# A change to a kernel

A Trainium2 kernel in Tile. Each change is traced through the code before it is run; then its result is given, and at the end why.

## The inputs

From the reference program:

~~~python
D_MODEL = 2048
BATCH = 1
SEQ = 256
DEPTH = 1
DEC_BATCH = 8
DEC_SEQ = 1
PAST_LEN = 2048
PAGE_SIZE = 128
HGRN_WIDTH = D_MODEL // 2
HGRN_HEAD_DIM = 128
HGRN_HEADS = HGRN_WIDTH // HGRN_HEAD_DIM
HGRN_CHUNK = 16
S5_WIDTH = D_MODEL - HGRN_WIDTH
S5_GROUP = 16
S5_GROUPS = S5_WIDTH // S5_GROUP
S5_STATE = 64
FFN_HIDDEN = -(-8 * D_MODEL // (3 * 256)) * 256
IN_PROJ_WIDTH = 4 * HGRN_WIDTH + S5_WIDTH + 2 * D_MODEL
RMS_EPS = 1e-6
kernel_name = 'hgrn2_s5_gated_hybrid_step'
_drawn_inputs = setup_inputs
def setup_inputs(seed: int = 0) -> dict:
    key = jax.random.key(seed)
    ks = jax.random.split(key, 26)
    nrm = jax.random.normal
    L, D, hw, sw = DEPTH, D_MODEL, HGRN_WIDTH, S5_WIDTH
    G, N, P = S5_GROUPS, S5_STATE, S5_GROUP
    inp = {}
    inp['x_prompt'] = nrm(ks[0], (BATCH, SEQ, D), jnp.float32)
    inp['x_sample'] = nrm(ks[1], (DEC_BATCH, DEC_SEQ, D), jnp.float32)
    inp['state_hgrn'] = 0.3 * nrm(ks[2], (L, DEC_BATCH, HGRN_HEADS, HGRN_HEAD_DIM, HGRN_HEAD_DIM), jnp.float32)
    inp['state_s5_re'] = 0.1 * nrm(ks[3], (L, DEC_BATCH, G, N), jnp.float32)
    inp['state_s5_im'] = 0.1 * nrm(ks[4], (L, DEC_BATCH, G, N), jnp.float32)
    inp['lb_logits'] = 0.1 * nrm(ks[5], (L + 1, hw), jnp.float32)
    inp['norm1_g'] = 1.0 + 0.02 * nrm(ks[6], (L, D), jnp.float32)
    inp['w_in'] = nrm(ks[7], (L, D, IN_PROJ_WIDTH), jnp.float32) * D ** -0.5
    inp['hgrn_norm_g'] = 1.0 + 0.02 * nrm(ks[8], (L, hw), jnp.float32)
    inp['s5_lam_re'] = -0.5 + 0.01 * nrm(ks[9], (L, G, N), jnp.float32)
    inp['s5_lam_im'] = (math.pi * jnp.arange(N, dtype=jnp.float32))[None, None, :] + 0.01 * nrm(ks[10], (L, G, N), jnp.float32)
    inp['s5_log_dt'] = jax.random.uniform(ks[11], (L, G), jnp.float32, math.log(1e-3), math.log(1e-1))
    inp['s5_B_re'] = nrm(ks[12], (L, G, N, P), jnp.float32) * (2 * P) ** -0.5
    inp['s5_B_im'] = nrm(ks[13], (L, G, N, P), jnp.float32) * (2 * P) ** -0.5
    inp['s5_C_re'] = nrm(ks[14], (L, G, P, N), jnp.float32) * N ** -0.5
    inp['s5_C_im'] = nrm(ks[15], (L, G, P, N), jnp.float32) * N ** -0.5
    inp['s5_D'] = nrm(ks[16], (L, sw), jnp.float32)
    inp['w_s5_glu'] = nrm(ks[17], (L, sw, 2 * sw), jnp.float32) * sw ** -0.5
    inp['w_proj_a'] = nrm(ks[18], (L, hw, D), jnp.float32) * hw ** -0.5
    inp['w_proj_b'] = nrm(ks[19], (L, sw, D), jnp.float32) * sw ** -0.5
    inp['w_out'] = nrm(ks[20], (L, D, D), jnp.float32) * D ** -0.5
    inp['norm2_g'] = 1.0 + 0.02 * nrm(ks[21], (L, D), jnp.float32)
    inp['w_ffn_up'] = nrm(ks[22], (L, D, 2 * FFN_HIDDEN), jnp.float32) * D ** -0.5
    inp['w_ffn_down'] = nrm(ks[23], (L, FFN_HIDDEN, D), jnp.float32) * FFN_HIDDEN ** -0.5
    inp['final_norm_g'] = 1.0 + 0.02 * nrm(ks[24], (D,), jnp.float32)
    return inp
def setup_inputs(seed=0):
    import zlib
    import numpy as np
    out = dict(_drawn_inputs(seed))
    spreads = {}
    factors = {'hgrn_norm_g': 8.0,
     's5_lam_re': 4.736,
     's5_C_re': 2.929,
     's5_C_im': 2.877,
     'norm2_g': 3.941,
     'final_norm_g': 2.819}
    for name, (base, spread) in spreads.items():
        noise = np.random.default_rng([zlib.crc32(name.encode()), seed]).standard_normal(out[name].shape)
        drawn = base * np.exp(spread * noise) if base else spread * noise
        out[name] = jnp.asarray(drawn.astype(out[name].dtype))
    for name, factor in factors.items():
        out[name] = (out[name] * factor).astype(out[name].dtype)
    return out
~~~

## The kernel

This version passes the check below. Parts that the changes do not touch are left out, as marked.

~~~python
import math
from contextlib import ExitStack
import concourse.bass as bass
import concourse.tile as tile
from concourse import mybir
from concourse._compat import with_exitstack
from concourse.masks import make_identity
F32 = mybir.dt.float32
F32R = mybir.dt.float32r
I32 = mybir.dt.int32
AF = mybir.ActivationFunctionType
ALU = mybir.AluOpType
MUL, ADD, SUB = ALU.mult, ALU.add, ALU.subtract
PSUM = bass.MemoryType.PSUM
DRAM = bass.MemoryType.DRAM
P = 128
D = 2048
NP = 256
NS = 8
NT = NP + NS
KD = D // P
HW = 1024
FF = 5632
NFF = FF // P
EPS = 1e-6
UK = 4
UN = 256
DEBUG = True
NRAW = 4
NSPL = 3
LATE = 130.0
SLACK = 0.0
AHEAD = 2500.0
AHEAD_S5 = 2500.0
PA = 7
TURN = "u0 u1 h0 u2 u3 h1 b0 h2 b1 h3 b2 b3 b4 b5 b6 b7".split()
def bc(ap, axis, n):
    shape = list(ap.shape)
    shape.insert(axis, n)
    return ap.unsqueeze(axis).broadcast_to(shape)
@with_exitstack
def hybrid_step(ctx: ExitStack, tc: tile.TileContext, x_prompt, x_sample, state_hgrn, state_s5_re,
# ... lines 43 to 47 left out
    PE, V, S, G = nc.tensor, nc.vector, nc.scalar, nc.gpsimd
    ctx.enter_context(tc.manual_schedule())
    clk = {"pe": 0.0, "v": 0.0, "a": 0.0, "g": 0.0, "q": 0.0}
    st = {"dma": 0, "split": 0, "mm": 0, "slot": 0, "cur": None, "table": None}
    wrote, read, rings, who = {}, {}, {}, {}
    def name_of(ap):
        t = ap.tensor
        n = t.name
        if n not in who:
            who[n] = None
            tag, meta = getattr(t, "tag", None), getattr(t, "tag_meta", None)
            bufs = getattr(meta, "bufs", None)
            if tag and bufs:
                ring = rings.setdefault(str(tag), [])
                ring.append(n)
# ... lines 63 to 66 left out
    def run(e, ns, out, ins, late=0.0):
# ... lines 68 to 70 left out
        for n in names:
            if not (e == "pe" and who[n] == "pe"):
                t = max(t, wrote.get(n, 0.0) + LATE)
        if who[o] != e:
# ... lines 75 to 85 left out
    def size(ap):
        n = 1
        for d in ap.shape[1:]:
            n *= d
        return n
    def tt(out, a, b, op):
        V.tensor_tensor(out, a, b, op=op)
        return run("v", 70 + 1.04 * size(out), out, (a, b))
    def stt(out, a, s, b, op0, op1):
        V.scalar_tensor_tensor(out, a, s, b, op0=op0, op1=op1)
        return run("v", 70 + 1.04 * size(out), out, (a, s, b))
    def ts(out, a, s1, s2=None, op0=MUL, op1=None):
        if op1 is None:
            V.tensor_scalar(out, a, s1, s2, op0=op0)
        else:
            V.tensor_scalar(out, a, s1, s2, op0=op0, op1=op1)
        return run("v", 70 + 0.6 * size(out), out, (a, s1, s2))
    def vcopy(out, a):
        V.tensor_copy(out, a)
        return run("v", 70 + 0.8 * size(out), out, (a,))
    def scan(out, a, b):
        V.tensor_tensor_scan(out, a, b, 0.0, op0=MUL, op1=ADD)
        return run("v", 70 + 1.04 * size(out), out, (a, b))
    def where(out, m, a):
        V.copy_predicated(out, m, a)
        return run("v", 70 + 1.04 * size(out), out, (out, m, a))
    def act(out, a, f=AF.Copy, **kw):
        S.activation(out, a, f, **kw)
        ns = 94 + 0.84 * size(out)
        if f not in (AF.Copy, AF.Square) and f != st["table"]:
            st["table"] = f
            ns += 1283
        return run("a", ns, out, (a, kw.get("scale"), kw.get("bias")))
    def mm(out, lhsT, rhs, start, stop):
        PE.matmul(out, lhsT, rhs, start=start, stop=stop)
        m = lhsT.shape[-1]
        run("pe", max(24, 0.4 * size(rhs)) if m <= 32 else max(214, 1.7 * size(rhs)), out, (lhsT, rhs))
    def tp(out, a, idn):
        PE.transpose(out, a, idn)
        run("pe", 109, out, (a, idn))
    def gdma(out, a):
        G.dma_start(out, a)
        run("g", 1000, out, (a,), 2500)
    const = ctx.enter_context(tc.tile_pool(name="const", bufs=1))
    wraw_p = ctx.enter_context(tc.tile_pool(name="wraw", bufs=NRAW))
    whi_p = ctx.enter_context(tc.tile_pool(name="whi", bufs=NSPL))
    wlo_p = ctx.enter_context(tc.tile_pool(name="wlo", bufs=NSPL))
    xa = ctx.enter_context(tc.tile_pool(name="xa", bufs=1))
    dram = ctx.enter_context(tc.tile_pool(name="dram", bufs=1, space=DRAM))
    accp = ctx.enter_context(tc.tile_pool(name="acc", bufs=2, space=PSUM))
    psp = ctx.enter_context(tc.tile_pool(name="ps", bufs=1, space=PSUM))
    free = [0, 1, 2, 3]
    class Bank:
        def __init__(self):
            self.k = free.pop(0)
            self.t = psp.tile([P, 512], F32, tag=f"ps{self.k}", name=f"ps{self.k}")
        def done(self):
            free.append(self.k)
    def banks(n):
        return [Bank() for _ in range(n)]
    wl = []
    def wlist(w, k, cols):
        for c in cols:
            k0 = 0
            while k0 < k:
                n = min(UK, k - k0)
                wl.append(w[k0 * P:(k0 + n) * P, c:c + UN].rearrange("(c p) n -> p c n", p=P))
                k0 += n
# ... lines 154 to 172 left out
    def load_to(n):
        while st["dma"] < min(n, len(wl)):
            i = st["dma"]
            k = wl[i].shape[1]
            t = wraw_p.tile([P, UK, UN], F32, tag="raw", name="raw")
            nc.sync.dma_start(t[:, :k], wl[i])
            run("q", 350 * k, t, (), 2000)
            raws[i] = (t, k)
            st["dma"] += 1
    def split_to(n):
        while st["split"] < min(n, len(wl)):
            i = st["split"]
            t, k = raws.pop(i)
            hi = whi_p.tile([P, UK, UN], F32R, tag="hi", name="hi")
            lo = wlo_p.tile([P, UK, UN], F32R, tag="lo", name="lo")
            act(hi[:, :k], t[:, :k])
            tt(lo[:, :k], t[:, :k], hi[:, :k].bitcast(F32), SUB)
            his[i] = (hi, lo, k)
            st["split"] += 1
    tasks, evacs = [], []
    class Side:
        def __init__(self, gen, ahead=0.0):
            self.gen, self.ahead, self.at = gen, ahead, 0
            self.dep = self.done = 0.0
        def due(self):
            return self.at <= st["slot"] and self.dep <= clk["pe"] + SLACK
        def step(self):
            st["cur"], was = self, self.done
# ... lines 201 to 206 left out
            if n:
                self.dep = self.done
                if self.done == was:
                    self.at = st["slot"] + 1
            return True
    def Task(gen, ahead=AHEAD):
        tasks.append(Side(gen, ahead))
    def push_evac(r):
        if hasattr(r, "send"):
            evacs.append(Side(r))
    def evac_step(force=False):
        if not evacs or not (force or evacs[0].due()):
            return False
        if not evacs[0].step():
            evacs.pop(0)
        return True
    def flush():
        while evac_step(True):
            pass
    class X:
        def __init__(self, hi, lo, ready=0):
            self.hi, self.lo, self.ready, self.when = hi, lo, ready, {}
        def split(self, a, b, src, scale=None, eng=None):
            act(self.hi[:, a:b], src)
            yield 1
            self.upto(b, tt(self.lo[:, a:b], src, self.hi[:, a:b].bitcast(F32), SUB))
        def upto(self, b, when):
            for c in range(self.ready, b):
                self.when[c] = when
            self.ready = b
    def advance(hurry=False):
        st["slot"] += 1
        while evac_step():
            pass
        for t in list(tasks):
            while (hurry or t.due()) and (hurry or max(clk["v"], clk["a"]) <= clk["pe"] + t.ahead):
                if not t.step():
                    tasks.remove(t)
                    break
                if hurry:
                    break
    def run_until(cond):
        n = 0
        if DEBUG and not cond():
            import traceback
            print("hurry at", st["slot"], {k: round(v / 1e3) for k, v in clk.items()}, traceback.extract_stack()[-2].lineno)
        while not cond():
            advance(True)
            n += 1
            assert n < 5000, "the side tasks don't move"
    def finish_tasks():
        run_until(lambda: not tasks)
    def gemm(x, k, evac):
        acc = accp.tile([P, 2, 512], F32, tag="acc", name="acc")
        k0 = 0
        while k0 < k:
            i = st["mm"]
            load_to(i + NRAW + NSPL - 1)
            split_to(i + NSPL)
            advance_evacs()
            hi, lo, n = his.pop(i)
            while x.ready < k0 + n:
                if not evac_step(True):
                    run_until(lambda: evacs or x.ready >= k0 + n)
            t = max([wrote[name_of(w)] for w in (hi, lo)] + [x.when[k0 + n - 1]]) + LATE
            if k0 == 0:
                t = max(t, read.get(name_of(acc), 0.0))
            clk["pe"] = max(clk["pe"], t)
            for j in range(2):
                o = acc[:, j, :NT]
                for q in range(n):
                    s = slice(P * j, P * j + P)
                    PE.matmul(o, hi[:, q, s], x.hi[:, k0 + q], start=(k0 + q == 0), stop=False)
                    PE.matmul(o, hi[:, q, s], x.lo[:, k0 + q], start=False, stop=False)
                    PE.matmul(o, lo[:, q, s], x.hi[:, k0 + q], start=False, stop=(k0 + q == k - 1))
                clk["pe"] += 339 * n
                for w in (hi, lo):
                    read[name_of(w)] = clk["pe"]
                wrote[name_of(acc)] = clk["pe"]
                advance()
            k0 += n
            st["mm"] += 1
        st["ended"] = (evac, acc[:, :, :NT])
    def advance_evacs():
        if "ended" in st:
            evac, acc = st.pop("ended")
            push_evac(evac(acc))
    def drain():
        advance_evacs()
        flush()
    def flat(t):
        return t.rearrange("p a c -> p (a c)")
    ident = const.tile([P, P], F32, name="ident")
    make_identity(nc, ident)
    ones = const.tile([P, P], F32, name="ones")
    V.memset(ones, 1.0)
    epst = const.tile([P, 1], F32, name="epst")
    V.memset(epst, EPS)
    warm = const.tile([P, 1], F32, name="warm")
    act(warm, epst, AF.Sqrt)
    gvec = const.tile([P, 80], F32, name="gvec")
    lbt = const.tile([P, 8], F32, name="lbt")
    omlb = const.tile([P, 8], F32, name="omlb")
    sgb_d = dram.tile([8, P, 2, NT], F32, name="sgb_d")
    is_d = dram.tile([4, NS, 2 * P], F32, name="is_d")
    u_d = [dram.tile([2, 4, P, 72], F32, name=f"u_d{p}") for p in range(4)]
    h = X(xa.tile([P, KD, NT], F32R, tag="xh", name="h_hi"), xa.tile([P, KD, NT], F32R, tag="xl", name="h_lo"))
    def rsqrt_small(out, v, t):
        act(out, v, AF.Sqrt)
        V.reciprocal(out, out)
        tt(t, out, out, MUL)
        tt(t, t, v, MUL)
        ts(t, t, -0.5, 1.5, MUL, ADD)
        tt(out, out, t, MUL)
    blocks = [(0, P, x_prompt[0, 0:P]), (P, P, x_prompt[0, P:NP]), (NP, NS, x_sample[:, 0])]
    mix = ctx.enter_context(ExitStack())
    mixp = mix.enter_context(tc.tile_pool(name="mix", bufs=1))
    u_de = mixp.tile([P, 8, 4, 72], F32, name="u_de")
    oaf = mixp.tile([P, 8, NT], F32, name="oaf")
    startx = ctx.enter_context(ExitStack())
    sp = startx.enter_context(tc.tile_pool(name="start", bufs=1))
    xb = []
    for o, n, src in blocks:
        xb.append(sp.tile([n, D], F32, name=f"x{o}"))
    for b in (2, 0, 1):
        for q in range(2):
            nc.sync.dma_start(xb[b][:, q * 1024:(q + 1) * 1024], blocks[b][2][:, q * 1024:(q + 1) * 1024])
    gn = sp.tile([80, P], F32, name="gn")
    r0 = 0
    for a, n in ((norm1_g[0], 16), (norm2_g[0], 16), (final_norm_g, 16), (hgrn_norm_g[0], 8), (s5_D[0], 8)):
        nc.scalar.dma_start(gn[r0:r0 + n], a.rearrange("(c p) -> c p", p=P))
        r0 += n
    nc.scalar.dma_start(gn[64:80], lb_logits.rearrange("a (c p) -> (a c) p", p=P))
    load_to(NRAW)
    pg, = banks(1)
    tp(pg.t[:, :80], gn, ident[:80, :80])
    vcopy(gvec, pg.t[:, :80])
    pg.done()
    ss = sp.tile([P, 4], F32, name="ss")
    ss2 = sp.tile([P, 4], F32, name="ss2")
    V.memset(ss, 0.5)
    V.memset(ss2, 0.5)
    sq = sp.tile([P, 1024], F32, name="sq")
    sq2 = sp.tile([P, 1024], F32, name="sq2")
    for b in (2, 0, 1):
        n = blocks[b][1]
        act(sq[:n], xb[b][:, 0:1024], AF.Square, accum_out=ss[:n, b:b + 1])
        V.scalar_tensor_tensor(sq2[:n], xb[b][:, 1024:2048], 1.0, xb[b][:, 1024:2048], op0=MUL, op1=MUL,
                               accum_out=ss2[:n, b:b + 1])
    rs = sp.tile([P, 4], F32, name="rs")
    rt = sp.tile([P, 4], F32, name="rt")
    tt(ss, ss, ss2, ADD)
    ts(ss, ss, 1.0 / D, EPS, MUL, ADD)
    rsqrt_small(rs, ss, rt)
    dg = sp.tile([NS, NS], F32, name="dg")
    ts(dg, ident[:NS, :NS], rs[:NS, 2:3])
    for q in range(2):
        s = slice(1024 * q, 1024 * q + 1024)
        ts(xb[0][:, s], xb[0][:, s], rs[:, 0:1])
        if q:
            act(xb[1][:, s], xb[1][:, s], scale=rs[:, 1:2])
        else:
            ts(xb[1][:, s], xb[1][:, s], rs[:, 1:2])
    split_to(2)
    def h_evac():
        for c in range(KD):
            px, = banks(1)
            cc = slice(c * P, c * P + P)
            for b in range(2):
                tp(px.t[:, b * P:b * P + P], xb[b][:, cc], ident)
            mm(px.t[:, NP:NT], xb[2][:, cc], dg, True, True)
            act(h.hi[:, c], px.t[:, :NT], scale=gvec[:, c:c + 1])
            stt(h.lo[:, c], px.t[:, :NT], gvec[:, c:c + 1], h.hi[:, c].bitcast(F32), MUL, SUB)
            px.done()
            h.upto(c + 1, clk["v"])
            yield 0
    push_evac(h_evac())
    def lb_evac():
        lt = const.tile([P, 4, 8], F32, name="lt")
        tt(lt[:, 0], gvec[:, 64:72], gvec[:, 72:80], ALU.max)
        tt(lt[:, 1], gvec[:, 64:72], lt[:, 0], SUB)
        tt(lt[:, 2], gvec[:, 72:80], lt[:, 0], SUB)
        act(lt[:, 1:3], lt[:, 1:3], AF.Exp)
        yield 2
        tt(lt[:, 3], lt[:, 1], lt[:, 2], ADD)
        V.reciprocal(lt[:, 3], lt[:, 3])
        tt(lbt, lt[:, 1], lt[:, 3], MUL)
        ts(omlb, lbt, -1.0, 1.0, MUL, ADD)
    push_evac(lb_evac())
    g2, gf = gvec[:, 16:32], gvec[:, 32:48]
    hng, s5d = gvec[:, 48:56], gvec[:, 56:64]
    s5x = ctx.enter_context(ExitStack())
    s5p = s5x.enter_context(tc.tile_pool(name="s5", bufs=1, side="right"))
    s5t = s5x.enter_context(tc.tile_pool(name="s5t", bufs=2, side="right"))
    V.memset(u_de[:, :, 0:3, 64:72], 0.0)
    u_st, u_done = {}, set()
    def small(shape, name):
        return s5p.tile(shape, F32, name=name)
    ext = [small([P, 4, 4, 2, 16], f"ext{k}") for k in range(2)]
    CA = [small([P, 4, 4, 2, 16], f"CA{k}") for k in range(2)]
    Kb = small([P, 3, P], "Kb")
    mk = small([P, 4, 64], "mk")
    E = [small([P, 4, 64], f"E{k}") for k in range(2)]
    H = [small([P, 4, 73], f"H{k}") for k in range(2)]
# ... lines 411 to 419 left out
    def u_evac(p):
        def f(acc):
            for j in range(2):
                n = 2 * p + j
                act(u_de[:, n, :, 0:64], acc[:, j, 0:NP].rearrange("p (c s) -> p s c", s=4))
                act(u_de[:, n, 3, 64:72], acc[:, j, NP:NT])
            gdma(u_d[p].rearrange("n s q c -> q n s c"), u_de[:, 2 * p:2 * p + 2])
            u_done.add(p)
            if p < 2:
                stack_u(p)
        return f
    def stack_u(p):
        v = s5t.tile([P, 2, 4, 72], F32, tag="ust", name="ust")
        for s in range(4):
            for n in range(2):
                gdma(v[32 * s:32 * s + 32, n], u_d[p][n, s].rearrange("(b q) c -> q b c", b=4))
        u_st[2 * p], u_st[2 * p + 1] = v[:, 0], v[:, 1]
    def own_exp(out, x, tmp):
# ... lines 438 to 442 left out
        ts(n, t, magic, None, SUB)
        stt(r, n, -0.693359375, x, MUL, ADD)
        stt(r, n, 2.12194440e-4, r, MUL, ADD)
        ts(p, r, 1.9875691500e-4)
        yield 0
        for c in (1.3981999507e-3, 8.3334519073e-3, 4.1665795894e-2, 1.6666665459e-1, 5.0000001201e-1, 1.0):
            stt(p, p, c, r, ADD, MUL)
        yield 0
        ti = t.bitcast(I32)
        ts(ti, ti, 23, None, ALU.logical_shift_left)
        stt(out, p, 1.0, t, ADD, MUL)
    def sincos(s, c, th, tmp, itmp):
        t, n, r, r2 = (tmp[:, k] for k in range(4))
        ts(t, th, 2.0 / math.pi, 12582912.0, MUL, ADD)
        ts(n, t, 12582912.0, None, SUB)
        stt(r, n, -1.5703125, th, MUL, ADD)
        stt(r, n, -4.837512969970703125e-4, r, MUL, ADD)
        stt(r, n, -7.54978995489188216e-8, r, MUL, ADD)
        tt(r2, r, r, MUL)
        yield 0
        ts(s, r2, -1.9515295891e-4)
        for k in (8.3321608736e-3, -1.6666654611e-1):
            stt(s, s, k, r2, ADD, MUL)
        stt(s, s, 1.0, r, ADD, MUL)
        yield 0
        ts(c, r2, 2.443315711809948e-5)
        for k in (-1.388731625493765e-3, 4.166664568298827e-2, -0.5):
            stt(c, c, k, r2, ADD, MUL)
        ts(c, c, 1.0, None, ADD)
        yield 0
# ... lines 473 to 485 left out
    def cmul(o_re, o_im, a_re, a_im, b_re, b_im, t1, t2):
        tt(t1, a_re, b_re, MUL)
        tt(t2, a_im, b_im, MUL)
        tt(o_re, t1, t2, SUB)
        tt(t1, a_re, b_im, MUL)
        tt(t2, a_im, b_re, MUL)
        tt(o_im, t1, t2, ADD)
    pn = small([96, P], "pn")
    ld2 = small([96, 2], "ld2")
    nc.scalar.dma_start(pn[0:32], s5_lam_re[0].rearrange("(t g) n -> t (g n)", g=2))
    nc.scalar.dma_start(pn[32:64], s5_lam_im[0].rearrange("(t g) n -> t (g n)", g=2))
    nc.scalar.dma_start(ld2[64:96], s5_log_dt[0].rearrange("(t g) -> t g", g=2))
    h0n = small([P, 2, 2, P], "h0n")
    for r, a in enumerate((state_s5_re, state_s5_im)):
        nc.scalar.dma_start(h0n[:, r], a[0].rearrange("b (t g) n -> (b t) (g n)", g=2).rearrange("(a p) x -> p a x", p=P))
    BC = {}
    def load_bc(nt):
        Bs = s5t.tile([P, 2, 4, 16], F32, tag="Bs", name="Bs")
        Cn = s5t.tile([P, 2, 64], F32, tag="Cn", name="Cn")
        for r, (b, c) in enumerate(((s5_B_re, s5_C_re), (s5_B_im, s5_C_im))):
            rows = b[0].rearrange("g n c -> (g n) c")[512 * nt:512 * nt + 512]
            gdma(Bs[:, r], rows.rearrange("(t p) c -> p t c", p=P))
            gdma(Cn[:, r], c[0].rearrange("g c n -> (g c) n")[P * nt:P * nt + P])
        BC[nt] = (Bs, Cn)
    load_bc(0)
    def s5_task():
        while len(free) < 2:
            yield 1
        pt, ph = banks(2)
        vcopy(pn[64:96].rearrange("t (g n) -> t g n", g=2), bc(ld2[64:96], 2, 64))
        V.tensor_reduce(gmask[:, 0:1], rowg, axis=mybir.AxisListType.X, op=ADD)
        tp(pt.t[:, :96], pn, ident[:96, :96])
        for r in range(2):
            for a in range(2):
                tp(ph.t[:, r * 256 + a * 128:r * 256 + a * 128 + 128], h0n[:, r, a], ident)
        yield 2
        par = small([P, 3, 32], "par")
        vcopy(flat(par), pt.t[:, :96])
        lr, li, ld = (par[:, k] for k in range(3))
        h0 = small([P, 2, 8, 32], "h0")
        act(h0.rearrange("p r b t -> p (r b t)"), ph.t)
        pt.done()
        ph.done()
        tmp = small([P, 4, 32], "tmp")
        itmp = s5p.tile([P, 3, 32], I32, name="itmp")
        dt, mag, th, cs, sn = (small([P, 32], k) for k in ("dt", "mag", "th", "cs", "sn"))
        yield from own_exp(dt, ld, tmp)
        yield 0
        tt(th, li, dt, MUL)
        tt(dt, lr, dt, MUL)
        yield from own_exp(mag, dt, tmp)
# ... lines 537 to 543 left out
        A = [a[:, :, 1] for a in Ap]
# ... lines 545 to 571 left out
        Z = [small([P, 32, 4], f"Z{k}") for k in range(2)]
        q1, q2 = (s5t.tile([P, 256], F32, tag=f"t{k}", name=f"t{k}") for k in range(2))
# ... lines 574 to 577 left out
        W = [small([P, 2, 32], f"W{k}") for k in range(2)]
        cmul(nr, rd, cs, sn, cs, sn, t1, t2)
        cmul(W[0][:, 0], W[1][:, 0], nr, rd, nr, rd, t1, t2)
        u1, u2 = (s5t.tile([P, 256], F32, tag=f"t{k}", name=f"t{k}") for k in (2, 3))
        for lv in range(2):
# ... lines 583 to 585 left out
            for k in range(3):
# ... lines 587 to 590 left out
                yield 0
                if k == 2 and lv:
                    break
                o = (W[0][:, 1], W[1][:, 1]) if k == 2 else (q1[:, 32 * k:32 * k + 32], q2[:, 32 * k:32 * k + 32])
                cmul(*o, wr, wi, wr, wi, t1, t2)
                wr, wi = o
# ... lines 597 to 601 left out
        gi = s5p.tile([P, 2], I32, name="gi")
# ... lines 603 to 613 left out
        def four(k):
            return s5t.tile([P, 256], F32, tag=f"t{k}", name=f"t{k}")
        for nt in range(8):
            T = slice(4 * nt, 4 * nt + 4)
# ... lines 618 to 622 left out
            if nt + 1 < 8:
                load_bc(nt + 1)
            for g in range(2):
                act(cx[:, :, g], Cn, scale=gmask[:, g:g + 1])
            p1, p2, p3, p4 = (four(k).rearrange("p (t j c) -> p t j c", t=4, j=4) for k in range(4))
            zr4, zi4 = (bc(z[:, T], 3, 16) for z in Z)
# ... lines 629 to 638 left out
            for g in range(2):
                s = slice(64 * g, 64 * g + 64)
                act(ext[0][s, :, :, g], p1[s])
                act(ext[1][s, :, :, g], p3[s])
# ... lines 643 to 646 left out
            for r in range(2):
                tp(pc.t[:, r * P:r * P + P], cx[:, r].rearrange("p g n -> p (g n)"), ident)
            yield 2
            pcv = pc.t[:, 0:256].rearrange("p (r t x) -> p r t x", r=2, t=4)
            for g in range(2):
                s = slice(64 * g, 64 * g + 64)
                act(Cc[s], pcv[s, :, :, 16 * g:16 * g + 16])
            act(nCi, Cc[:, 1], scale=-1.0)
            pc.done()
            while len(free) < 2:
                yield 1
            pw = banks(2)
            for r in range(2):
                for b in range(4):
                    tp(pw[r].t[:, b * P:b * P + P], ext[r][:, b].rearrange("p j g c -> p (j g c)"), ident)
            yield 1
            p1, p2, p3, p4 = (four(k).rearrange("p (t j c) -> p t j c", t=4, j=4) for k in range(4))
# ... lines 664 to 677 left out
            for g in range(2):
                s = slice(64 * g, 64 * g + 64)
                act(CA[0][s, :, :, g], p1[s])
                act(CA[1][s, :, :, g], p3[s])
# ... lines 682 to 693 left out
            for b in range(4):
                s = slice(32 * b, 32 * b + 32)
                for r in range(2):
                    mm(pk.t[s, 0:96], ext[r][:, b, 3].rearrange("p g c -> p (g c)"),
                       CA[r][:, b, 0:3].rearrange("p j g c -> p (j g c)"), r == 0, r == 1)
            a1, a2 = (four(q).rearrange("p (t k j) -> p t k j", t=4, k=8) for q in range(2, 4))
# ... lines 700 to 703 left out
            for b in range(4):
                s = slice(32 * b, 32 * b + 32)
                act(Kb[s, :, s], pk.t[s, 0:96].rearrange("p (j c) -> p j c", j=3))
            pk.done()
# ... lines 708 to 711 left out
            for r in range(2):
                t = pvb[r].t
                for b in range(4):
                    mm(t[:, b * 72:b * 72 + 72], W1[r][:, b], u_st[nt][:, b], True, True)
                pv.append(t[:, 0:288].rearrange("p (b c) -> p b c", b=4))
            yield 2
# ... lines 718 to 735 left out
            yield 0
            c1, c2 = (four(q).rearrange("p (t j) -> p t j", j=64) for q in (0, 2))
            tt(c1, E[0], xr, MUL)
            tt(c2, E[1], xi, MUL)
            tt(H[0][:, :, 1:65], c1, c2, SUB)
            yield 0
            c1, c2 = (four(q).rearrange("p (t j) -> p t j", j=64) for q in (0, 2))
            tt(c1, E[0], xi, MUL)
            tt(c2, E[1], xr, MUL)
            tt(H[1][:, :, 1:65], c1, c2, ADD)
            yield 2
            for r in range(2):
# ... lines 748 to 753 left out
            ud = u_de[:, nt]
            mm(yt[:, 0:216], Kb[:, 0], flat(ud[:, 0:3]), True, False)
            mm(yt[:, 72:216], Kb[:, 1], flat(ud[:, 0:2]), False, False)
            mm(yt[:, 144:216], Kb[:, 2], ud[:, 0], False, False)
            for s in range(4):
                for r in range(2):
                    for b in range(4):
                        j = s + 1 if s < 3 else 0
                        rhs = H[r][:, b, 0:72] if s < 3 else H[r][:, b, 1:73]
                        mm(yt[32 * b:32 * b + 32, 72 * s:72 * s + 72], CA[r][:, b, j].rearrange("p g c -> p (g c)"),
                           rhs, False, s == 3 and r == 1)
                if s % 2:
                    yield 1
            yield 1
            stt(flat(ud), flat(ud), s5d[:, nt:nt + 1], yt[:, 0:288], MUL, ADD)
            yb.done()
        u_done.add("y")
# ... lines 771 to 774 left out
        for r in range(2):
            tp(po.t[0:32, r * P:r * P + P], hp[:, r], ident)
        for r in range(2):
            for a in range(2):
                tp(po2.t[:, (2 * r + a) * P:(2 * r + a + 1) * P],
                   hs[:, r, 4 * a:4 * a + 4].rearrange("p b t -> p (b t)"), ident)
        yield 2
        fo = small([32, 2, P], "fo")
# ... lines 783 to 786 left out
        po2.done()
        for r, (a, b) in enumerate(((re_prompt, re_sample), (im_prompt, im_sample))):
            gdma(a[0, 0].rearrange("(t g) n -> t (g n)", g=2), fo[:, r])
            gdma(b[0].rearrange("b (t g) n -> (b t) (g n)", g=2).rearrange("(a p) x -> p a x", p=P), fo2[:, r])
# ... lines 791 to 795 left out
    hp1 = hgx.enter_context(tc.tile_pool(name="hg1", bufs=1))
    hp2 = hgx.enter_context(tc.tile_pool(name="hg2", bufs=2))
    smask = hp1.tile([P, 512], F32, name="smask")
    V.memset(smask, 1.0)
    V.memset(smask.rearrange("p (c t) -> p c t", t=16)[:, :, 0], 0.0)
    cmask = hp1.tile([P, 2, P], F32, name="cmask")
# ... lines 802 to 808 left out
    q2 = hp1.tile([P, 4, 8, 16], F32, name="q2")
    k2 = hp1.tile([P, 4, 8, 16], F32, name="k2")
    qz = hp1.tile([P, NS, 32], F32, name="qz")
    V.memset(qz, 0.0)
    sel = hp1.tile([P, NS], F32, name="sel")
    tt(sel, ident[:, 0:NS], ident[:, 32:32 + NS], ADD)
    tt(sel, sel, ident[:, 64:64 + NS], ADD)
    tt(sel, sel, ident[:, 96:96 + NS], ADD)
    V.memset(q2[:, :, 0:4], 0.0)
    V.memset(k2[:, :, 4:8], 0.0)
    fa = hp1.tile([P, 4, 32], F32, name="fa")
    fr = hp1.tile([P, 4, 32], F32, name="fr")
    V.memset(fa, 0.0)
    V.memset(fr, 0.0)
    for lv, (k, r, a0, a1) in enumerate(((2, 1, 0, 0), (4, 2, 3, 4), (8, 4, 5, 8), (8, 0, 1, 8))):
        V.memset(fr[:, lv].rearrange("p (c k) -> p c k", k=k)[:, :, r], 1.0)
        if a1 > a0:
            V.memset(fa[:, lv].rearrange("p (c k) -> p c k", k=k)[:, :, a0:a1], 1.0)
    hd = [dict() for _ in range(4)]
    def og_evac(p):
        def f(acc):
            if p > 1:
                run_until(lambda: hd[p - 2].get("back", 0) == 2)
            def steps():
                sg = hp1.tile([P, 2, NT], F32, tag="sg", name="sg")
                og = hp2.tile([P, 2, NT], F32, tag="ogs", name="ogs")
                act(sg, acc, AF.Sigmoid)
                yield 1
                tt(og, acc, sg, MUL)
                hd[p]["og"] = og
            return steps()
        return f
    def f_evac(p):
        def g(acc):
            if p:
                run_until(lambda: "fk" in hd[p - 1])
            def steps():
                sg = hp1.tile([P, 2, NT], F32, tag="sg", name="sg")
                f = hp1.tile([P, 2, NT], F32, tag="f", name="f")
                act(sg, acc, AF.Sigmoid)
                yield 1
                for j in range(2):
                    n = 2 * p + j
                    ts(f[:, j], sg[:, j], omlb[:, n:n + 1], lbt[:, n:n + 1], MUL, ADD)
                hd[p]["f"] = f
            return steps()
        return g
    def q_evac(p):
        def g(acc):
            d = hd[p]
            run_until(lambda: "e" in d)
            e1, e2 = d["e"]
            qp = acc[:, :, 0:NP]
            tt(e1, qp, e1, MUL)
            tt(e2, qp, e2, MUL)
            vcopy(d["sm"][:, 2], acc[:, :, NP:NT])
            d["q"] = True
        return g
    def i_evac(p):
        def g(acc):
            if p:
                run_until(lambda: "ix" in hd[p - 1])
            t = hp1.tile([P, 2, NT], F32, tag="i", name="i")
            act(t, acc)
            hd[p]["i"] = t
        return g
    def front_task(p):
        d = hd[p]
        while "f" not in d or (p and "s1" not in hd[p - 1]):
            yield 1
        yield 1
        f = d["f"]
        sm = hp2.tile([P, 3, 2, NS], F32, tag="sm", name="sm")
        d["sm"] = sm
        k = hp1.tile([P, 2, NP], F32, tag="k", name="k")
        act(k, f[:, :, 0:NP], AF.Copy, scale=-1.0, bias=1.0)
        g = hp1.tile([P, 2, NP], F32, tag="g", name="g")
        act(g, f[:, :, 0:NP], AF.Ln)
        vcopy(sm[:, 0], f[:, :, NP:NT])
        ts(sm[:, 1], f[:, :, NP:NT], -1.0, 1.0, MUL, ADD)
        d["fk"] = True
        yield 1
        b = hp1.tile([P, 2, NP], F32, tag="b", name="b")
        scan(flat(b), smask, flat(g))
        e1, e2 = (hp1.tile([P, 2, NP], F32, tag=f"e{q}", name=f"e{q}") for q in range(1, 3))
# ... lines 894 to 900 left out
        act(e2, g, AF.Exp)
        act(e3, g, AF.Exp, scale=-1.0)
        tt(bch, bch[:, :, 15:16].broadcast_to([P, 32, 16]), bch, SUB)
        yield 1
        act(e4, b, AF.Exp)
        d["e"] = (e1, e2)
        dec = hp1.tile([P, 34], F32, tag="dec", name="dec")
        decr = hp1.tile([P, 34], F32, tag="decr", name="decr")
# ... lines 909 to 912 left out
        fq = hp1.tile([P, 4, 32], F32, tag="fq", name="fq")
        fk = hp1.tile([P, 4, 32], F32, tag="fk", name="fk")
        fw = hp1.tile([P, 4, 32], F32, tag="fw", name="fw")
# ... lines 916 to 919 left out
        dtot = hp1.tile([P, 2], F32, tag="dtot", name="dtot")
# ... lines 921 to 925 left out
        kd, ku = e3, e4
        while "q" not in d or (p and hd[p - 1].get("back", 0) < 2):
            yield 1
        qin, qd = e1, e2
        q1 = hp1.tile([P, 8, 2, 16], F32, tag="q1", name="q1")
        k1 = hp1.tile([P, 8, 2, 16], F32, tag="k1", name="k1")
        q3 = hp1.tile([P, 2, 8, 16], F32, tag="q3", name="q3")
        k3 = hp1.tile([P, 32, 16], F32, tag="k3", name="k3")
        lvl = lambda f, lv, n: f[:, lv].rearrange("p (a k) -> p a k", k=n)
        rev = lambda lv, n: fk[:, lv, ::-1].rearrange("p (a k) -> p a k", k=n)
        by = lambda t, n: ch(t).rearrange("p (a k) t -> p a k t", k=n)
# ... lines 937 to 949 left out
        sc = hp1.tile([P, 4, P], F32, tag="sc", name="sc")
# ... lines 951 to 953 left out
        for j in range(2):
            plv, pdg = pas[j].t[:, 0:2 * P], pas[j].t[:, 2 * P:4 * P]
            for m in range(2):
                c0 = t0 = m * P
                b = 2 * j + m
                tp(pkn.t[:, b * P:b * P + P], k3[:, b], ident)
                mm(pdg[:, c0:c0 + P], kd[:, j, t0:t0 + P], qd[:, j, t0:t0 + P], True, True)
                mm(plv[:, c0:c0 + P], k2f[:, b], q2f[:, b], True, False)
                for a in range(2):
                    mm(plv[64 * a:64 * a + 32, c0 + 64 * a + 32:c0 + 64 * a + 64], k1[:, 2 * b + a], q1[:, 2 * b + a],
                       False, False)
                for a in range(4):
                    s = t0 + 32 * a
                    mm(plv[32 * a:32 * a + 16, c0 + 32 * a + 16:c0 + 32 * a + 32], ku[:, j, s:s + 16],
                       qin[:, j, s + 16:s + 32], False, True)
                yield 1
        yield 1
# ... lines 971 to 977 left out
        knat = hp1.tile([P, 4, P], F32, tag="knat", name="knat")
# ... lines 979 to 987 left out
        for j in range(2):
            tp(pis.t[0:NS, j * P:j * P + P], it[:, j, NP:NT], ident)
        for j in range(2):
            for m in range(2):
                c0 = (2 * j + m) * P
                tp(pin.t[:, c0:c0 + P], it[:, j, m * P:m * P + P], ident)
        d["ix"] = True
        yield 2
        isn = hp1.tile([NS, 2 * P], F32, tag="isn", name="isn")
        act(isn, pis.t[0:NS, 0:2 * P])
        gdma(is_d[p], isn)
        d["is"] = True
        inat = hp1.tile([P, 4, P], F32, tag="inat", name="inat")
        act(flat(inat), pin.t)
# ... lines 1002 to 1008 left out
        for q in range(4):
            mm(pds.t[:, q * P:q * P + P], knat[:, q], inat[:, q], True, True)
        yield 2
        s1 = hp1.tile([P, 2, P], F32, tag="s1", name="s1")
        s2 = hp1.tile([P, 2, P], F32, tag="s2", name="s2")
# ... lines 1014 to 1016 left out
        for j in range(2):
            stt(s2[:, j], s1[:, j], dtot[:, j:j + 1], pdv[:, j, 1], MUL, ADD)
        pds.done()
        gdma(hg_prompt[0, 0, 2 * p:2 * p + 2].rearrange("h k v -> k h v"), s2)
        d["s1"] = s1
    def sample_task(p):
        d = hd[p]
        while p and hd[p - 1].get("back", 0) < 2:
            yield 1
        s0 = []
        for j in range(2):
            t = hp2.tile([P, NS, P], F32, tag="s0", name="s0")
# ... lines 1029 to 1033 left out
        def ibcast(j):
            t = hp1.tile([P, NS, P], F32, tag="ib", name="ib")
            gdma(t, is_d[p, :, j * P:j * P + P].partition_broadcast(P))
            return t
        ib = ibcast(0)
        for j in range(2):
            for m in range(NS):
                act(s0[j][:, m], s0[j][:, m], scale=sm[:, 0, j, m:m + 1])
                if m % 2:
                    yield 0
# ... lines 1044 to 1053 left out
    def back_task(p, j):
# ... lines 1055 to 1064 left out
        inat, sc, s1 = d["inat"], d["sc"], d["s1"]
        rows = pm.t[:, 2 * P + NS:3 * P + NS]
        for i in range(2):
            for b in range(4):
                m = 4 * i + b
                mm(rows[32 * b:32 * b + 32], qz[:, m], d[f"smp{j}"][:, m], i == 0, i == 1)
        o = po.t[:, 0:NT]
        mm(o[:, 0:P], inat[:, 2 * j], sc[:, 2 * j], True, True)
        mm(o[:, P:NP], inat[:, 2 * j + 1], sc[:, 2 * j + 1], True, False)
        mm(o[:, P:NP], s1[:, j], d["q3"][:, j], False, True)
        ro = hp1.tile([P, P], F32, tag="ro", name="ro")
        act(ro, rows)
        yield 1
        mm(o[:, NP:NT], ro, sel, True, True)
        yield 2
        o2 = hp2.tile([P, NT], F32, tag="o2", name="o2")
        act(o2, o, AF.Square)
        yield 2
        mm(pm.t[:, 0:NT], ones, o2, True, True)
        yield 2
        act(o2, pm.t[:, 0:NT], AF.Ln, scale=1.0 / P, bias=epst)
        act(o2, o2, AF.Exp, scale=-0.5)
        yield 1
        t = oaf[:, n]
        stt(t, o, hng[:, n:n + 1], o2, MUL, MUL)
        po.done()
        pm.done()
        tt(t, t, d["og"][:, j], MUL)
        d["back"] = d.get("back", 0) + 1
    def gb_evac(p):
        def f(acc):
            sg = hp1.tile([P, 2, NT], F32, tag="sg", name="sg")
            act(sg, acc, AF.Sigmoid)
            gdma(sgb_d[p], sg)
        return f
# ... lines 1100 to 1112 left out
    mg = mgx.enter_context(tc.tile_pool(name="mg", bufs=1))
    mg2 = mgx.enter_context(tc.tile_pool(name="mg2", bufs=2))
    part = mg.tile([P, KD, NT], F32, name="part")
    oa = X(mg.tile([P, 8, NT], F32R, name="oa_hi"), mg.tile([P, 8, NT], F32R, name="oa_lo"))
    def oa_evac():
        for n in range(0, 8, 2):
            yield from oa.split(n, n + 2, oaf[:, n:n + 2])
    push_evac(oa_evac())
    def sig_evac(sg):
        return lambda acc: act(sg, acc, AF.Sigmoid)
    def pa_evac(p, sg):
        return lambda acc: tt(part[:, 2 * p:2 * p + 2], acc, sg, MUL)
    def pa_pair(p):
        sg = mg2.tile([P, 2, NT], F32, tag="sga", name="sga")
        gemm(h, KD, sig_evac(sg))
        gemm(oa, 8, pa_evac(p, sg))
    z = X(mg.tile([P, 8, NT], F32R, name="z_hi"), mg.tile([P, 8, NT], F32R, name="z_lo"))
    def z_task():
        while "y" not in u_done:
            yield 1
        for n in range(8):
            zt = mg2.tile([P, NT], F32, tag="zt", name="zt")
            act(zt[:, 0:NP].rearrange("p (c s) -> p s c", s=4), u_de[:, n, :, 0:64], AF.Gelu)
            act(zt[:, NP:NT], u_de[:, n, 3, 64:72], AF.Gelu)
            yield 0
            act(z.hi[:, n], zt)
            z.upto(n + 1, tt(z.lo[:, n], zt, z.hi[:, n].bitcast(F32), SUB))
            yield 0
# ... lines 1141 to 1145 left out
    xtp = ctx.enter_context(tc.tile_pool(name="x2", bufs=1, side="right"))
    x2 = xtp.tile([P, KD, NT], F32, name="x2")
    obx = ctx.enter_context(ExitStack())
    obp = obx.enter_context(tc.tile_pool(name="ob", bufs=1, side="right"))
    xrp = obx.enter_context(tc.tile_pool(name="xr", bufs=2, side="right"))
    ob = X(obp.tile([P, 8, NT], F32R, name="ob_hi"), obp.tile([P, 8, NT], F32R, name="ob_lo"))
    def x_task():
        def load(q):
            xr = xrp.tile([P, 3, UN], F32, tag="xr", name="xr")
            for b, (o, n, src) in enumerate(blocks):
                gdma(xr[:n, b], src[:, q * UN:(q + 1) * UN])
            return xr
        ahead = [load(0)]
        for q in range(8):
# ... lines 1160 to 1163 left out
            for j in range(2):
                c = 2 * q + j
                while not free:
                    yield 1
                px, = banks(1)
                for b, (o, n, _) in enumerate(blocks):
                    tp(px.t[:, o:o + n], xr[:n, b, j * P:j * P + P], ident[:n, :n])
                yield 1
                act(x2[:, c], px.t[:, :NT])
                px.done()
    Task(x_task())
    def glu_evac(p, sg):
        def f(acc):
            t = mg2.tile([P, 2, NT], F32, tag="zo", name="zo")
            tt(t, acc, sg, MUL)
            yield 1
            yield from ob.split(2 * p, 2 * p + 2, t)
        return f
    for p in range(4):
        sg = mg2.tile([P, 2, NT], F32, tag="sga", name="sga")
# ... lines 1184 to 1187 left out
    mgd = X(xa.tile([P, KD, NT], F32R, tag="xh", name="m_hi"), xa.tile([P, KD, NT], F32R, tag="xl", name="m_lo"))
    def pb_evac(p, sg):
        def f(acc):
            tt(sg, acc, sg, MUL)
            yield 1
            tt(sg, sg, part[:, 2 * p:2 * p + 2], ADD)
            yield 1
            yield from mgd.split(2 * p, 2 * p + 2, sg)
        return f
    for p in range(8):
        sg = mg2.tile([P, 2, NT], F32, tag="sga", name="sga")
# ... lines 1199 to 1205 left out
    fp = ctx.enter_context(tc.tile_pool(name="ffn", bufs=1))
    fp2 = ctx.enter_context(tc.tile_pool(name="ffn2", bufs=2))
    x2g = X(fp.tile([P, KD, NT], F32R, name="x2g_hi"), fp.tile([P, KD, NT], F32R, name="x2g_lo"))
    ff = (fp.tile([P, 22, NT], F32R, name="ff_hi"), fp.tile([P, 22, NT], F32R, name="ff_lo"))
    sqa = fp.tile([P, NT], F32, name="sqa")
    V.memset(sqa, 0.0)
    def sumsq(p):
        sq = fp2.tile([P, 2, NT], F32, tag="sq", name="sq")
        act(sq, x2[:, 2 * p:2 * p + 2], AF.Square)
        yield 1
        for j in range(2):
            tt(sqa, sqa, sq[:, j], ADD)
    def out_evac(p):
        def f(acc):
            q = slice(2 * p, 2 * p + 2)
            tt(x2[:, q], acc, x2[:, q], ADD)
            yield 1
            for n in (2 * p, 2 * p + 1):
                act(x2g.hi[:, n], x2[:, n], scale=g2[:, n:n + 1])
            yield 1
            for n in (2 * p, 2 * p + 1):
                stt(x2g.lo[:, n], x2[:, n], g2[:, n:n + 1], x2g.hi[:, n].bitcast(F32), MUL, SUB)
            x2g.upto(2 * p + 2, clk["v"])
            yield from sumsq(p)
# ... lines 1230 to 1232 left out
    rst = fp.tile([P, NT], F32, name="rst")
    rv = fp.tile([P, NT], F32, name="rv")
    rt2 = fp.tile([P, NT], F32, name="rt2")
    def norm2_evac():
        yield 2
        pm, = banks(1)
        mm(pm.t[:, 0:NT], ones, sqa, True, True)
        yield 2
        ts(rv, pm.t[:, 0:NT], 1.0 / D, EPS, MUL, ADD)
        pm.done()
        V.memset(sqa, 0.0)
        rsqrt_small(rst, rv, rt2)
    advance_evacs()
    push_evac(norm2_evac())
    def g_evac(sl):
        def f(acc):
            t = fp2.tile([P, 2, NT], F32, tag="ft", name="ft")
            tt(t, acc, bc(rst, 1, 2), MUL)
            yield 1
            act(sl, t, AF.Silu)
        return f
    def up_evac(x, p, sl):
        def f(acc):
            t = fp2.tile([P, 2, NT], F32, tag="ft", name="ft")
            tt(t, acc, bc(rst, 1, 2), MUL)
            tt(t, t, sl, MUL)
            yield 1
            yield from x.split(2 * p, 2 * p + 2, t)
        return f
    def down_evac(p):
        return lambda acc: tt(x2[:, 2 * p:2 * p + 2], acc, x2[:, 2 * p:2 * p + 2], ADD)
    ynp = flat(xa.tile([P, KD, NT], F32, tag="xh", name="ynp"))[:, 0:2 * D].rearrange("p (m x) -> p m x", m=2)
    yns = flat(xa.tile([P, KD, NT], F32, tag="xl", name="yns"))[0:NS, 0:D]
    fin = {}
    def last_evac(p):
        def f(acc):
# ... lines 1269 to 1277 left out
            xg = fp2.tile([P, 2, NT], F32, tag="sl", name="xg")
# ... lines 1279 to 1293 left out
    for hf in range(2):
        fx = X(*ff)
        for p in range(11):
            sl = fp2.tile([P, 2, NT], F32, tag="sl", name="sl")
# ... lines 1298 to 1305 left out
    fr_ = fp.tile([P, 3, 4], F32, name="fr_")
# ... lines 1307 to 1319 left out
_INS = ['x_prompt', 'x_sample', 'state_hgrn', 'state_s5_re', 'state_s5_im', 'lb_logits', 'norm1_g', 'w_in',
        'hgrn_norm_g', 's5_lam_re', 's5_lam_im', 's5_log_dt', 's5_B_re', 's5_B_im', 's5_C_re', 's5_C_im', 's5_D',
        'w_s5_glu', 'w_proj_a', 'w_proj_b', 'w_out', 'norm2_g', 'w_ffn_up', 'w_ffn_down', 'final_norm_g']
_OUTS = [((1, 256, 2048), 'float32'), ((8, 1, 2048), 'float32'), ((1, 1, 8, 128, 128), 'float32'),
         ((1, 1, 64, 64), 'float32'), ((1, 1, 64, 64), 'float32'), ((1, 8, 8, 128, 128), 'float32'),
         ((1, 8, 64, 64), 'float32'), ((1, 8, 64, 64), 'float32')]
def kernel(**inputs):
# ... lines 1327 to 1333 left out
    for name in _INS:
        a = _np.ascontiguousarray(inputs[name])
        arrays[f"in_{name}_dram"] = a
        args.append(nc.dram_tensor(f"in_{name}_dram", a.shape, _mybir.dt.from_np(a.dtype), kind="ExternalInput").ap())
    for i, (shape, dtype) in enumerate(_OUTS):
        dt = _mybir.dt.from_np(_np.dtype(dtype))
        args.append(nc.dram_tensor(f"out_{i}_dram", shape, dt, kind="ExternalOutput").ap())
# ... lines 1341 to 1345 left out
~~~

## The check

Each version is built for the chip and then run in the instruction-level simulator with its race detector on. The run must end, and the outputs must be finite and agree with the reference within bounds. A version can fail by a data race, a semaphore race, a deadlock, NaN or inf, wrong values, a read of memory that it has not written, or a refusal by the build. The simulator fills memory that was never written with NaN and refuses most reads of bytes that still belong to an earlier tile. Tile gives a tile its slot at its first write; tiles of one tag take their slots in the order in which the code first writes them, while other ready work may be reordered; a deadlock over slots is found when the kernel is built.

## Change 1, to the kernel above

~~~diff
--- before.py
+++ after.py
@@ -262,7 +262,7 @@
         while k0 < k:
             i = st["mm"]
             load_to(i + NRAW + NSPL - 1)
-            split_to(i + NSPL)
+            split_to(i + (NSPL if i else 1))
             advance_evacs()
             hi, lo, n = his.pop(i)
             while x.ready < k0 + n:
@@ -328,7 +328,8 @@
     xb = []
     for o, n, src in blocks:
         xb.append(sp.tile([n, D], F32, name=f"x{o}"))
-    for b in (2, 0, 1):
+    nc.scalar.dma_start(xb[2], blocks[2][2])
+    for b in range(2):
         for q in range(2):
             nc.sync.dma_start(xb[b][:, q * 1024:(q + 1) * 1024], blocks[b][2][:, q * 1024:(q + 1) * 1024])
     gn = sp.tile([80, P], F32, name="gn")
@@ -337,48 +338,58 @@
         nc.scalar.dma_start(gn[r0:r0 + n], a.rearrange("(c p) -> c p", p=P))
         r0 += n
     nc.scalar.dma_start(gn[64:80], lb_logits.rearrange("a (c p) -> (a c) p", p=P))
-    load_to(NRAW)
+    load_to(4)
+    ss = sp.tile([P, 2, 3], F32, name="ss")
+    V.memset(ss, 0.5)
+    sq = sp.tile([P, 1024], F32, name="sq")
+    sq2 = sp.tile([P, 1024], F32, name="sq2")
+    def ssq_a(b, c0, c1, out):
+        n = blocks[b][1]
+        act(sq[:n, 0:c1 - c0], xb[b][:, c0:c1], AF.Square, accum_out=out[:n])
+    def ssq_v(b, c0, c1, out):
+        n = blocks[b][1]
+        V.scalar_tensor_tensor(sq2[:n, 0:c1 - c0], xb[b][:, c0:c1], 1.0, xb[b][:, c0:c1], op0=MUL, op1=MUL,
+                               accum_out=out[:n])
+    ssl = sp.tile([P, 1], F32, name="ssl")
+    rs = sp.tile([P, 3], F32, name="rs")
+    rt = sp.tile([P, 3], F32, name="rt")
+    def rows(b, a, c0, c1):
+        ts(xb[b][:, c0:c1], xb[b][:, c0:c1], rs[:blocks[b][1], a:a + 1])
+    ssq_a(2, 0, 1024, ss[:, 0, 1:2])
+    ssq_v(2, 1024, 2048, ss[:, 1, 1:2])
+    ssq_a(0, 0, 1024, ss[:, 0, 0:1])
+    ssq_v(0, 1024, 2048, ss[:, 1, 0:1])
+    tt(ss[:, 0, 0:2], ss[:, 0, 0:2], ss[:, 1, 0:2], ADD)
+    ts(ss[:, 0, 0:2], ss[:, 0, 0:2], 1.0 / D, EPS, MUL, ADD)
+    rsqrt_small(rs[:, 0:2], ss[:, 0, 0:2], rt[:, 0:2])
+    ssq_a(1, 0, 1024, ss[:, 0, 2:3])
+    rows(0, 0, 0, 512)
+    rows(2, 1, 0, 512)
+    ssq_v(1, 1024, 1536, ss[:, 1, 2:3])
+    ssq_a(1, 1536, 2048, ssl)
+    stt(ss[:, 0, 2:3], ss[:, 0, 2:3], ssl, ss[:, 1, 2:3], ADD, ADD)
+    ts(ss[:, 0, 2:3], ss[:, 0, 2:3], 1.0 / D, EPS, MUL, ADD)
+    rsqrt_small(rs[:, 2:3], ss[:, 0, 2:3], rt[:, 2:3])
+    rows(1, 2, 0, 512)
     pg, = banks(1)
     tp(pg.t[:, :80], gn, ident[:80, :80])
     vcopy(gvec, pg.t[:, :80])
     pg.done()
-    ss = sp.tile([P, 4], F32, name="ss")
-    ss2 = sp.tile([P, 4], F32, name="ss2")
-    V.memset(ss, 0.5)
-    V.memset(ss2, 0.5)
-    sq = sp.tile([P, 1024], F32, name="sq")
-    sq2 = sp.tile([P, 1024], F32, name="sq2")
-    for b in (2, 0, 1):
-        n = blocks[b][1]
-        act(sq[:n], xb[b][:, 0:1024], AF.Square, accum_out=ss[:n, b:b + 1])
-        V.scalar_tensor_tensor(sq2[:n], xb[b][:, 1024:2048], 1.0, xb[b][:, 1024:2048], op0=MUL, op1=MUL,
-                               accum_out=ss2[:n, b:b + 1])
-    rs = sp.tile([P, 4], F32, name="rs")
-    rt = sp.tile([P, 4], F32, name="rt")
-    tt(ss, ss, ss2, ADD)
-    ts(ss, ss, 1.0 / D, EPS, MUL, ADD)
-    rsqrt_small(rs, ss, rt)
-    dg = sp.tile([NS, NS], F32, name="dg")
-    ts(dg, ident[:NS, :NS], rs[:NS, 2:3])
-    for q in range(2):
-        s = slice(1024 * q, 1024 * q + 1024)
-        ts(xb[0][:, s], xb[0][:, s], rs[:, 0:1])
-        if q:
-            act(xb[1][:, s], xb[1][:, s], scale=rs[:, 1:2])
-        else:
-            ts(xb[1][:, s], xb[1][:, s], rs[:, 1:2])
-    split_to(2)
     def h_evac():
         for c in range(KD):
             px, = banks(1)
             cc = slice(c * P, c * P + P)
-            for b in range(2):
-                tp(px.t[:, b * P:b * P + P], xb[b][:, cc], ident)
-            mm(px.t[:, NP:NT], xb[2][:, cc], dg, True, True)
+            for b, (o, n, _) in enumerate(blocks):
+                tp(px.t[:, o:o + n], xb[b][:, cc], ident[:n, :n])
             act(h.hi[:, c], px.t[:, :NT], scale=gvec[:, c:c + 1])
             stt(h.lo[:, c], px.t[:, :NT], gvec[:, c:c + 1], h.hi[:, c].bitcast(F32), MUL, SUB)
             px.done()
             h.upto(c + 1, clk["v"])
+            if c % 4 == 1 and c < 12:
+                for b, a in ((0, 0), (2, 1), (1, 2)):
+                    rows(b, a, 128 * c + 384, 128 * c + 896)
+            if c % 4 == 2:
+                split_to(c // 4 + 2)
             yield 0
     push_evac(h_evac())
     def lb_evac():
@@ -507,8 +518,8 @@
             gdma(Bs[:, r], rows.rearrange("(t p) c -> p t c", p=P))
             gdma(Cn[:, r], c[0].rearrange("g c n -> (g c) n")[P * nt:P * nt + P])
         BC[nt] = (Bs, Cn)
-    load_bc(0)
     def s5_task():
+        load_bc(0)
         while len(free) < 2:
             yield 1
         pt, ph = banks(2)
~~~

### Trace

1. The diff, hunk by hunk.
 - `gemm`: the split count at `i == 0` falls from 3 to 1. It touches tags `raw` (4 slots) and `hi`, `lo` (3 slots each).
 - `xb[2]` is loaded by one DMA on the scalar queue. `xb[0]` and `xb[1]` stay on sync.
 - Statistics: `ss` becomes [P,2,3], `ssl` is new, and `rs` and `rt` have new shapes. `rows` scales xb in place, columns 0 to 511 first. `dg`, `ss2` and the early `split_to(2)` go.
 - `h_evac`: the sample block is transposed instead of multiplied by `dg`. Calls to `rows` at c = 1, 5, 9 and to `split_to` at c = 2, 6, 10, 14 are added.
 - `load_bc(0)` moves into `s5_task`.

2. Statistics. Column 0 of `ss[:, 0]` holds block 0, column 1 block 2, column 2 block 1. The sample block writes only 8 partitions of column 1, and `V.memset(ss, 0.5)` supplies the other 120, so the square root there sees a finite value. `ssq_v` fills the matching columns of `ss[:, 1]`. For block 1 the three pieces are 0:1024 in `ss[:, 0, 2:3]`, 1024:1536 in `ss[:, 1, 2:3]` and 1536:2048 in `ssl`. The stt adds all three. `ssl` is [P,1], all 128 partitions are written, and it is a legal per-partition scalar. Nothing is missing.

3. Are any columns scaled before their squares are taken, or transposed before they are scaled? `rows(0, 0, 0, 512)` follows both squares of block 0, and `rows(2, 1, 0, 512)` follows both of block 2. `rows(1, 2, 0, 512)` follows all three of block 1. In `h_evac`, c = 1 scales 512:1024, c = 5 scales 1024:1536 and c = 9 scales 1536:2048. Chunk 4 reads 512:640, chunk 8 reads 1024:1152 and chunk 12 reads 1536:1664, each after its scaling. The pairs (0,0), (2,1), (1,2) match the columns of `rs`. Each column is scaled exactly once.

4. Sample transpose. `tp(px.t[:, 256:264], xb[2][:, cc], ident[:8, :8])` takes [8,128] to [128,8]. Output columns 256 to 263 of fp32 stay inside one 2 KiB bank. The writers cover disjoint columns and none accumulates, so clearing written-bits costs nothing. This closes.

5. `load_bc(0)`. The body of `s5_task` now runs it first, and `BC[0]` is filled before the nt loop. Tags `Bs` and `Cn` have two slots each, as before. `rows` inside `load_bc` is a local name and does not overwrite the new function.

6. Raw slots. The passing code had two splits before the first `gemm`, so `load_to(6)` kept 6 - 2 = 4 raw tiles unreleased, exactly the 4 slots. Now `load_to(4)` is followed, at i = 0, by `load_to(6)` with `st["split"] == 0`. Raw tiles 4 and 5 take the slots of 0 and 1 while the readers of 0 and 1 are still to be written in the program. If each engine merely keeps its own order, the sync queue waits and ACT and DVE can still do split 0 and later split 1, so this alone is not a queue cycle. A builder that places strictly in program order would already stop here. The printed lines do not decide which.

7. Split slots. When does each added `split_to` run? At i = 0, `split_to(1)` makes hi0 and lo0. `x.ready` is 0, so `evac_step(True)` forces c = 0 to 3, and c = 2 calls `split_to(2)`, making hi1. The j = 0 matmuls on hi0 are then issued, followed by `advance()`.

8. `advance()` runs `while evac_step(): pass`. `h_evac` yields 0, and in `step` the printed lines set `dep` and `at` only under `if n:`. Its `at` is 0 and its `dep` 0.0, so `due()` stays true. Part of `step` is left out, but the printed assignments give a zero yield no delay. All of c = 4 to 15 is therefore issued inside this one call, between the j = 0 and j = 1 matmuls of i = 0.

9. Inside that call:
 - c = 6: `split_to(3)` makes hi2, the third slot.
 - c = 10: `split_to(4)` makes hi3, a fourth `hi` tile for 3 slots. It needs the slot of hi0.
 - c = 14: `split_to(5)` makes hi4, which needs the slot of hi1.
 hi0 is still to be read by the j = 1 matmuls of i = 0, written after this call. hi1 is still to be read by the matmuls of i = 1.

10. Could the engines drain regardless? The write of hi3 is `act(hi[:, :k], t[:, :k])` on ACT. ACT is strict FIFO, as the Trainium skill's PSUM page states for that queue. It waits for the j = 1 matmuls on PE. Ahead of those on PE stand the transposes of c = 11 to 15. Banks rotate through four: after `pg` used 0, c = 11 and c = 15 take the same bank. The c = 15 transpose must wait for `act(h.hi[:, 11], ...)`, which is behind the hi3 write on ACT. So ACT hi3 waits for PE j = 1, which sits behind PE c = 15, which waits for ACT c = 11, which sits behind ACT hi3. That is a closed ring.

11. hi4 closes a second one. Its ACT write waits for the i = 1 matmuls. Those need `x.hi` chunks 4 to 7, already present, but they also stand behind the c = 15 transpose and the i = 0, j = 1 matmuls on PE. `act(h.hi[:, 15], ...)` is behind hi4 as well. A later `split_to` cannot help, since the order was fixed when the program was written.

12. The passing code avoided both: `split_to(i + NSPL)` ran only at the head of `gemm`, when every matmul on tile i - 1 had been written, and `h_evac` made no splits. `tc.manual_schedule()` is entered at the top, which points to the written order being kept. Freer reordering, such as moving the c = 11 evacuation ahead of hi3, is the one escape.

13. Weighing. The arithmetic, the scaling and the new transposes hold. The slot demand does not: a fourth and a fifth `hi`/`lo` tile are first written while hi0 and hi1 still have unwritten readers, and the ring through ACT, PE and the four banks closes. The early raw loads of step 6 strain in the same direction. The forecast is a deadlock over slots, found at the build.

Verdict before the run: it deadlocks (chance of passing: 13 in 100).

### Result

The version deadlocked.

~~~text
DeadlockException: Deadlock detected!
Tile hi_312 (needed by I-314, InstActivation from kernel.py::113) is waiting for a slot of tag 'hi' (without tag= or offset=, a tile's tag is its name) of pool 'whi' (bufs=3); all of that tag's slots are held by hi_213, hi_238, hi_281.
Tile raw_431 (needed by I-432, InstDMACopy from kernel.py::178) is waiting for a slot of tag 'raw' (without tag= or offset=, a tile's tag is its name) of pool 'wraw' (bufs=4); all of that tag's slots are held by raw_131, raw_209, raw_211, raw_367.
Tile ps0_344 (needed by I-345, InstMatmult from kernel.py::124) is waiting for a slot of tag 'ps0' (without tag= or offset=, a tile's tag is its name) of pool 'ps' (bufs=1); all of that tag's slots are held by ps0_316.
If the tiles on a line above must be live at the same time, raise bufs= for their tag or give some of them another tag.
  line 1352, in kernel: with _tile.TileContext(nc) as tc:
~~~

## Trying a fix

Steps 9 and 10 found it: hi_312 is hi3, and tag `hi` (bufs=3) is held by hi_213, hi_238 and hi_281. ps0_344 behind ps0_316 is the bank ring; raw_431 likely follows. The repair must cap the split inside `h_evac` at `st["mm"] + NSPL`.

~~~diff
--- before.py
+++ after.py
@@ -390,5 +390,5 @@
                     rows(b, a, 128 * c + 384, 128 * c + 896)
             if c % 4 == 2:
-                split_to(c // 4 + 2)
+                split_to(min(c // 4 + 2, st["mm"] + NSPL))
             yield 0
     push_evac(h_evac())
~~~

While `st["mm"]` is 0, c = 10 and c = 14 now make no fourth or fifth split; hi3 is written at the head of i = 1, after every matmul on hi0 and after the evacuations of all chunks. Raw tiles 4 and 5 still wait for splits 0 and 1, but only the sync queue stands there. The remaining risk is a second fault in the new statistics or in the left-out lines; the arithmetic traced clean, so passing is likely. Chance of passing: 90 in 100.

The patched version passed the check.

The run confirms that the capped `split_to` calls in `h_evac` build and compute rightly in the simulator; the patched version was not run on a chip. The patch cures the fault and gives up the splits at c = 10 and c = 14. The first try's "must cap" is too strong: any bound that stops `h_evac` at three splits during i = 0 would do. The change's other hunks passed together; none was tested alone.

## Why change 1 failed

The rule that decides the case comes from the message and the code: a tag's slot is freed only when its readers have run, and under `tc.manual_schedule()` each engine keeps the written order. A write placed ahead of its slot's last reader is therefore harmless only if nothing leads from that write back to the reader. Before the change, `split_to(i + NSPL)` stood at the head of `gemm`, so every matmul on tile i - 1 was already written.

On a chip. The build stops while the instructions are being ordered, so no program exists and nothing reaches a chip.

The trace in hindsight. Step 10 decided it, with the tile order of steps 7 to 9; step 8 rested partly on left-out lines of `step`, and the message's tiles agree with it.

Step 11 is false: "hi4 closes a second one". The c = 15 transpose waits for the c = 11 evacuation, which is ahead of hi4 on ACT, and the i = 1 matmuls read only chunks 4 to 7, so no printed edge leads back to hi4. Only the hi3 ring is shown, so step 12's "avoided both" counts one ring too many.

Step 13 is false in "The early raw loads of step 6 strain in the same direction": the patched version keeps `load_to(6)` with no split made, and it passes.

Step 6's open doubt is settled: raw_209 and raw_211 obtained slots. Step 12's escape by reordering did not occur.

To carry over. When tile-producing calls move into a generator that a scheduler may run to its end between two matmul groups, count the tiles first written there against `bufs`, note which slots still have readers not yet written, and follow the in-order engine queues for a ring.
